# A change to a kernel

A Trainium2 kernel in raw Bass. Each change is traced through the code before it is run; then its result is given, and at the end why.

## The inputs

From the reference program:

~~~python
D_MODEL = 1024
BATCH = 1
SEQ = 256
DEPTH = 2
CHUNK = 64
N_MIXERS = 2
MIX_WIDTH = D_MODEL // 2
SGU_CHUNK = 128
SGU_HEADS = 4
SGU_HEAD_DIM = MIX_WIDTH // SGU_HEADS
CONV_WIDTH = 3
N_MEM = 256
XA_HEADS = 4
XA_HEAD_DIM = MIX_WIDTH // XA_HEADS
N_EXPERTS = 16
N_GROUPS = 4
GROUP_SIZE = N_EXPERTS // N_GROUPS
TOP_K = 2
D_EXPERT = D_MODEL // 2
N_A = (DEPTH + 1) // 2
N_B = DEPTH // 2
ALPHA = (2 * DEPTH) ** 0.25
BETA = (8 * DEPTH) ** -0.25
LN_EPS = 1e-5
H_A = 8
NOPE = 64
ROPE_D = 32
V_A = 64
Q_LORA = 256
KV_LORA = 128
W_A = H_A * V_A
H_B = 8
HD_B = 64
W_B = H_B * HD_B
H_C = 8
HD_C = 64
W_C = H_C * HD_C
DECAY_LORA = 64
AAA_LORA = 64
MV_LORA = 32
SHIFT_COLS = 3 * W_C + DECAY_LORA + AAA_LORA
ROPE_THETA = 10000.0
Q_BLOCK = 128
RWKV_DECAY_SCALE = 0.606531
GN_EPS = 64e-5
EPS = 1e-6
NEG_INF = -1e30
IN_SIZES = (Q_LORA, KV_LORA, ROPE_D, W_A,
            W_B, W_B, W_B, H_B, W_B,
            SHIFT_COLS, W_C,
            3 * D_MODEL)
IN_COLS = sum(IN_SIZES)
def setup_inputs(seed=0):
    out = dict(first_inputs(seed))
    for name, value in second_inputs(seed + 1).items():
        if name != "x":
            out[name + "_2"] = value
    return out
def setup_inputs(seed=0):
    import zlib
    import numpy as np
    out = dict(_drawn_inputs(seed))
    spreads = {}
    factors = {'sgu_ln_g': 3.352,
     'sgu_b': 2.82,
     'mla_qa_g_2': 8.0,
     'mla_kva_g_2': 8.0,
     'mla_q_g_2': 8.0,
     'mla_knope_g_2': 8.0,
     'mla_krope_g_2': 8.0,
     'fox_q_g_2': 8.0,
     'fox_k_g_2': 8.0,
     'rwkv_k_k_2': 4.502,
     'rwkv_lnx_g_2': 6.327,
     'rwkv_lnx_b_2': 6.379}
    for name, (base, spread) in spreads.items():
        noise = np.random.default_rng([zlib.crc32(name.encode()), seed]).standard_normal(out[name].shape)
        drawn = base * np.exp(spread * noise) if base else spread * noise
        out[name] = __import__('jax').numpy.asarray(drawn.astype(out[name].dtype))
    for name, factor in factors.items():
        out[name] = (out[name] * factor).astype(out[name].dtype)
    return out
~~~

## The kernel

This version passes the check below. Parts that the changes do not touch are left out, as marked.

~~~python
import concourse.bass as bass
from concourse import mybir
from contextlib import ExitStack
P = 128
T = 256
TT = T // P
D = 1024
KD = D // P
MIX = 512
KM = MIX // P
NHX = 4
XSCALE = P ** -0.5
NE, NG, GS = 16, 4, 4
F = 512
DEPTH = 2
ALPHA = (2 * DEPTH) ** 0.25
LN_EPS, RMS_EPS, GN_EPS = 1e-5, 1e-6, 64e-5
NH = 8
HC = 64
NOPE, ROPE, QK = 64, 32, 96
HALF = ROPE // 2
FOXK = 66
LAT = 416
CH = 64
DECAY = -0.606531
# ... lines 26 to 33 stand in the diff
C_ID, C_STRICT, C_INCL, C_BLOCK, C_TRI, C_ONES, C_ALPHA, C_LEV = [P * n for n in range(8)]
LEVELS = 6
C_CAUSAL = C_LEV + LEVELS * P
C_SCAN = C_CAUSAL + 3 * P
C_SGU = C_SCAN + 4 * P
C_COS = C_SGU + P
# ... lines 40 to 46 stand in the diff
W0, A0, KK, KA, RK, V0 = range(6)
R_SGUG, R_SGUB, R_SGUBIAS, R_RB = 0, MIX, 2 * MIX, 3 * MIX
NROWA = R_RB + NE
ROWS = {}
NROWS = 0
for _name, _n in (("norm", D), ("qa", 256), ("kva", 128), ("q", QK), ("kn", NOPE), ("kr", ROPE), ("fq", HC),
                  ("fk", HC), ("bf", NH), ("lg", MIX), ("lb", MIX)):
    ROWS[_name] = (NROWS, _n)
    NROWS += _n
def two_blocks(nc, x0, x0T, memT0, sguT, wfirst0, wfirst1, wmoe, wsecond, wff, lora, rw, consts, colp, rowa, lnrows, rows2, out):
# ... lines 57 to 59 left out
    AX = mybir.AxisListType.X
    MUL, ADD, SUB, MAX, MIN = ALU.mult, ALU.add, ALU.subtract, ALU.max, ALU.min
    ctx = ExitStack()
    with ctx:
        def sb(name, n):
            return ctx.enter_context(nc.sbuf_tensor(name, [P, n], f32))[:, :]
        semaphores = {}
        def sem(name):
            if name not in semaphores:
                semaphores[name] = ctx.enter_context(nc.semaphore(name))
            return semaphores[name]
        def v3(ap, a):
            return ap.rearrange("p (a b) -> p a b", a=a)
        def v4(ap, a, b):
            return ap.rearrange("p (a b c) -> p a b c", a=a, b=b)
        ring = sb("ring", RING * SLOT)
        cst = sb("cst", NCONST)
        col = sb("col", NCOLP)
        x_nat = v3(sb("x_nat", TT * D), TT)
        y_nat = v3(sb("y_nat", TT * D), TT)
        xT = v3(sb("xT", KD * T), KD)
# ... lines 81 to 87 stand in the diff
            def __init__(self, at=0):
                self.at = at
            def __call__(self, *shape):
                n = 1
                for s in shape:
                    n *= s
                ap = arena[:, self.at:self.at + n]
                self.at += n
                assert self.at <= ARENA, self.at
                if len(shape) == 2:
                    return v3(ap, shape[0])
                if len(shape) == 3:
                    return v4(ap, shape[0], shape[1])
                return ap
        def bc(ap, *shape):
            return ap.to_broadcast(list(shape))
        def mat(c):
            return cst[:, c:c + P]
        def mat4(c):
            return bc(mat(c).unsqueeze(1), P, 4, P)
        ident = mat(C_ID)
        def per_channel(ap, n):
            return bc(ap.unsqueeze(2), P, ap.shape[1], n)
        def per_column(ap, n):
            return bc(ap.unsqueeze(1), P, n, ap.shape[1])
        S_BN, S_MV, S_VAR, S_RSTD = small[:, 0:24], small[:, 24:28], small[:, 28:60], small[:, 60:92]
        S_MX, S_NM, S_SUM, S_RS = small[:, 92:108], small[:, 108:124], small[:, 124:140], small[:, 140:156]
# ... lines 115 to 136 stand in the diff
        rlT, klT, vlT = sh[:, 0:4, :], sh[:, 4:8, :], sh[:, 8:12, :]
        lora_sb = c2(1152)
        wup, vdown, vup = lora_sb[:, 0:512], v3(lora_sb[:, 512:640], 4), lora_sb[:, 640:1152]
        wff_sb = c2(KD, NH)
        oT = c2(4, T)
        vfirst = c2(4, T)
        merged = y_nat
        base2 = c2.at
        ca = Carve(base2)
# ... lines 146 to 169 left out
        def flat2(ap):
            return ap.rearrange("p a b -> p (a b)")
# ... lines 172 to 187 left out
        bank_full = [sem(f"bank_full{b}") for b in range(8)]
        bank_free = [sem(f"bank_free{b}") for b in range(8)]
        dve_step, act_step = sem("dve_step"), sem("act_step")
# ... lines 191 to 194 left out
            def next(self, name):
                self.seen[name] = self.seen.get(name, 0) + 1
                return self.seen[name]
            def sends(self, s):
                first = 1 if s in bank_free else 0
                self.sent[s.name] = self.sent.get(s.name, first) + 1
                self.last, self.value = s, self.sent[s.name]
                return 1
        class TensorCounts(Counts):
# ... lines 204 to 209 left out
            def reuse(self, b):
                self.uses[b] += 1
                return self.uses[b]
            def used(self, b):
                return self.uses[b] + 1
            def close(self):
                if self.open:
# ... lines 217 to 223 stand in the diff
            def load(src, width):
                nonlocal n
                if n >= RING:
                    sp.wait_ge(sem("ring_free"), n - RING + 1)
                s = n % RING
                sp.dma_start(ring[:, s * SLOT:s * SLOT + width], src).then_inc(sem(f"ring_full{s}"), 16)
                n += 1
            sp.dma_start(x_nat, x0).then_inc(sem("x_loaded"), 16)
            for i in range(DEPTH):
                at = 0
# ... lines 234 to 246 stand in the diff
                    load(wsecond[l, :, at:at + width], width)
                    at += width
            sp.wait_ge(sem("x_ready"), 2 * DEPTH + DEPTH)
            sp.dma_start(out, x_nat).then_inc(sem("out_stored"), 16)
            sp.wait_ge(sem("out_stored"), 16)
        @block.gpsimd
        def _(pool):
            pool.dma_start(cst, consts).then_inc(sem("cst_loaded"), 16)
            pool.dma_start(xT, x0T).then_inc(sem("xT_loaded"), 16)
            pool.dma_start(memT, memT0).then_inc(sem("memT_loaded"), 16)
            pool.dma_start(col, colp).then_inc(sem("par_loaded"), 16)
            pool.dma_start(sgw, sguT).then_inc(sem("par_loaded"), 16)
            pool.dma_start(rowa_sb, rowa[0, :].partition_broadcast(P)).then_inc(sem("par_loaded"), 16)
            pool.dma_start(rwt, rw).then_inc(sem("par_loaded"), 16)
            for n in range(2 * DEPTH):
                if n:
                    pool.wait_ge(sem("x_ready"), n)
                pool.dma_start(rows[:, 0:2 * D], lnrows[n, :].partition_broadcast(P)).then_inc(sem("rows_loaded"), 16)
            for l in range(DEPTH):
                pool.wait_ge(sem("x_ready"), 2 * DEPTH + l)
                pool.dma_start(rows, rows2[l, :].partition_broadcast(P)).then_inc(sem("rows_loaded"), 16)
                pool.dma_start(lora_sb, lora[l, :, :]).then_inc(sem("lora_loaded"), 16)
                pool.dma_start(wff_sb, wff[l, :, :, :]).then_inc(sem("lora_loaded"), 16)
        @block.tensor
        def _(pe_eng):
            pe = TensorCounts()
            def mark(ins, full):
                if full is not None:
                    ins.then_inc(bank_full[full], 1)
                elif pe.pending:
                    pe.pending -= 1
                    ins.then_inc(sem("ring_free"), 1)
            def mm(o, lhsT, rhs, start=True, stop=True, full=None, loose=False):
                mark(nc.tensor.matmul(o, lhsT, rhs, start=start, stop=stop, skip_group_check=loose), full)
            def tr(o, i, full=None):
                mark(nc.tensor.transpose(o, i, ident), full)
# ... lines 283 to 288 left out
            def transpose_tokens(src):
                for g, b in enumerate((0, 5, 1, 6)):
                    tt, half = g // 2, g % 2
                    pe_eng.wait_ge(bank_free[b], pe.reuse(b))
# ... lines 293 to 322 left out
            for i in range(DEPTH):
# ... lines 324 to 358 left out
                for h in range(NHX):
                    pe_eng.wait_ge(sem("p_ready"), pe.next("p_ready"))
                    b = 5 + h % 3
                    pe_eng.wait_ge(bank_free[b], pe.reuse(b))
# ... lines 363 to 368 left out
                    pe_eng.wait_ge(bank_free[4], pe.reuse(4))
# ... lines 370 to 383 left out
                transpose_tokens(x_nat)
                if i == 0:
                    pe_eng.wait_ge(sem("par_loaded"), 64)
                pe_eng.wait_ge(bank_free[5], pe.reuse(5))
                bank = banks[5]
                for tt in range(TT):
# ... lines 390 to 451 stand in the diff
                    for g in range(4):
                        tt, hg = g // 2, g % 2
                        pe_eng.wait_ge(bank_free[bs[g]], pe.reuse(bs[g]))
                        bank = banks[bs[g]]
                        for h in range(4):
                            tr(bank[0:kdim, h * P:(h + 1) * P], src[:, tt, hg * 4 + h, 0:kdim], full=bs[g] if h == 3 else None)
# ... lines 458 to 464 left out
            def scores(kdim):
                for h in range(NH):
                    b = h % NDB
                    pe_eng.wait_ge(bank_free[b], pe.reuse(b))
# ... lines 469 to 471 left out
            def apply(vn):
                for h in range(NH):
# ... lines 474 to 476 left out
                    pe_eng.wait_ge(bank_free[b], pe.reuse(b))
# ... lines 478 to 715 left out
        def _(act_eng):
            act = Counts()
            act.shifts = 0
            def copy_out(o, b, bank_ap, func=ACT.Copy):
                act_eng.wait_ge(bank_full[b], act.next(("full", b)))
                nc.scalar.activation(o, bank_ap, func).then_inc(bank_free[b], act.sends(bank_free[b]))
# ... lines 722 to 729 left out
            for i in range(DEPTH):
# ... lines 731 to 734 left out
                if i == 0:
# ... lines 736 to 738 left out
                    act_eng.wait_ge(bank_full[5], act.next(("full", 5)))
                    nc.scalar.activation(vv[:, 1, :], banks[5][:, :], ACT.Gelu).then_inc(bank_free[5], act.sends(bank_free[5]))
                    act_eng.wait_ge(act.last, act.value)
                    nc.scalar.activation(S_MARK[:, 0:1], vv[:, 1, 0:1], ACT.Copy).then_inc(sem("gelu_done"), act.sends(sem("gelu_done")))
                    roots(2)
                else:
# ... lines 745 to 748 left out
                    act_eng.wait_ge(act.last, act.value)
                    nc.scalar.activation(S_MARK[:, 0:1], cgT[:, 3, 0:1], ACT.Copy).then_inc(sem("gelu_done"), act.sends(sem("gelu_done")))
                for h in range(NHX):
                    act_eng.wait_ge(sem("max_ready"), act.next("max_ready"))
                    for tt in range(TT):
                        ins = nc.scalar.activation(xsc[:, h, tt, :], xsc[:, h, tt, :], ACT.Exp, bias=S_NM[:, h * TT + tt:h * TT + tt + 1],
                                                   scale=XSCALE, accum_out=S_SUM[:, h * TT + tt:h * TT + tt + 1])
                    ins.then_inc(sem("exp_done"), act.sends(sem("exp_done")))
                for h in range(NHX):
                    b = 5 + h % 3
                    copy_out(xPT[:, h, :, :], b, v3(banks[b][:, :], 2))
                roots(2)
                turned_x()
                act_eng.wait_ge(bank_full[5], act.next(("full", 5)))
# ... lines 763 to 778 stand in the diff
                    act_shift(5 + m, 2)
            def act_shift(b, tiles):
                if act.shifts:
                    act_eng.wait_ge(sem("shift_done"), act.next("shift_done"))
                act.shifts += 1
                act_eng.wait_ge(bank_full[b], act.next(("full", b)))
                nc.scalar.activation(pcol[:, 0:tiles, 1:T + 1], v3(banks[b][:, 0:tiles * T], tiles), ACT.Copy).then_inc(bank_free[b], act.sends(bank_free[b]))
                act_eng.wait_ge(act.last, act.value)
                nc.scalar.activation(S_MARK[:, 0:1], pcol[:, tiles - 1, T:T + 1], ACT.Copy).then_inc(sem("shift_in"), act.sends(sem("shift_in")))
# ... lines 788 to 794 left out
            def softmax():
                for half in range(2):
                    act_eng.wait_ge(sem("max_ready"), act.next("max_ready"))
                    for h in range(4):
                        for tt in range(TT):
                            at = half * 8 + tt * 4 + h
                            span = Pm[:, half * 4 + h, 0:P] if tt == 0 else Pm[:, half * 4 + h, P:3 * P]
                            ins = nc.scalar.activation(span, span, ACT.Exp, bias=S_NM[:, at:at + 1], accum_out=S_SUM[:, at:at + 1])
                    ins.then_inc(sem("exp_done"), act.sends(sem("exp_done")))
# ... lines 804 to 877 left out
        def _(dve_eng):
# ... lines 879 to 882 left out
            def copy_out(o, b, bank_ap):
                dve_eng.wait_ge(bank_full[b], dve.next(("full", b)))
                v.tensor_copy(o, bank_ap).then_inc(bank_free[b], dve.sends(bank_free[b]))
# ... lines 886 to 919 left out
            for i in range(DEPTH):
# ... lines 921 to 982 left out
                v.tensor_tensor(v3(S_SEL, TT), v3(S_SC, TT), per_column(rowa_sb[:, R_RB:R_RB + NE], TT), ADD).then_inc(dve_step, dve.sends(dve_step))
                dve_eng.wait_ge(dve.last, dve.value)
                pairs = v3(S_BIG[:, 0:48], TT * NG)
                v.tensor_tensor(pairs[:, :, 0:3], sel4[:, :, 1:4], bc(sel4[:, :, 0:1], P, TT * NG, 3), ADD).then_inc(dve_step, dve.sends(dve_step))
                v.tensor_tensor(pairs[:, :, 3:5], sel4[:, :, 2:4], bc(sel4[:, :, 1:2], P, TT * NG, 2), ADD).then_inc(dve_step, dve.sends(dve_step))
                v.tensor_tensor(pairs[:, :, 5:6], sel4[:, :, 3:4], sel4[:, :, 2:3], ADD).then_inc(dve_step, dve.sends(dve_step))
                dve_eng.wait_ge(dve.last, dve.value)
                v.tensor_reduce(S_GSC, pairs, AX, MAX).then_inc(dve_step, dve.sends(dve_step))
                dve_eng.wait_ge(dve.last, dve.value)
                def ranks(vals, a, dst):
                    other = bc(vals.unsqueeze(2), P, a, GS, GS)
                    own = bc(vals.unsqueeze(3), P, a, GS, GS)
                    n = a * GS * GS
                    gt, eq = S_BIG[:, 0:n], S_BIG2[:, 0:n]
                    v.tensor_tensor(v4(gt, a, GS), other, own, ALU.is_gt).then_inc(dve_step, dve.sends(dve_step))
                    v.tensor_tensor(v4(eq, a, GS), other, own, ALU.is_equal).then_inc(dve_step, dve.sends(dve_step))
                    dve_eng.wait_ge(dve.last, dve.value)
                    v.tensor_tensor(v3(eq, a), v3(eq, a), per_column(cst[:, C_TIE:C_TIE + GS * GS], a), MUL).then_inc(dve_step, dve.sends(dve_step))
                    dve_eng.wait_ge(dve.last, dve.value)
                    v.tensor_tensor(gt, gt, eq, ADD).then_inc(dve_step, dve.sends(dve_step))
                    dve_eng.wait_ge(dve.last, dve.value)
# ... lines 1004 to 1034 stand in the diff
            dve_eng.wait_ge(dve.last, dve.value)
            def squares(src, a, n, dst):
                s = v3(sq[:, 0:a * n], a)
                v.tensor_tensor(s, src, src, MUL).then_inc(dve_step, dve.sends(dve_step))
                dve_eng.wait_ge(dve.last, dve.value)
                v.tensor_reduce(dst, s, AX, ADD).then_inc(dve_step, dve.sends(dve_step))
            def mean_eps(at, n, width, eps, last):
                ins = v.tensor_scalar(S_VAR[:, at:at + n], S_VAR[:, at:at + n], 1.0 / width, eps, MUL, ADD)
                if last:
                    ins.then_inc(sem("var_ready"), dve.sends(sem("var_ready")))
                else:
                    ins.then_inc(dve_step, dve.sends(dve_step))
            def scaled(view, r, gain, a, n):
                v.tensor_tensor(view, view, per_channel(r, n), MUL).then_inc(dve_step, dve.sends(dve_step))
                dve_eng.wait_ge(dve.last, dve.value)
                v.tensor_tensor(view, view, per_column(gain, a), MUL).then_inc(dve_step, dve.sends(dve_step))
# ... lines 1051 to 1068 left out
            def shift(l, first, tiles):
# ... lines 1070 to 1072 left out
                for m in range(tiles):
                    mu = 12 + l * CP_LAYER + first + m
                    ins = v.scalar_tensor_tensor(sh[:, first + m, :], dcol[:, m, :], col[:, mu:mu + 1], pcol[:, m, 1:T + 1], MUL, ADD)
# ... lines 1076 to 1082 left out
            def softmax(scale):
                for half in range(2):
# ... lines 1085 to 1089 left out
                    hs, at = slice(4 * half, 4 * half + 4), 8 * half
# ... lines 1091 to 1094 left out
            def normalise():
                for half in range(2):
                    hs, at = slice(4 * half, 4 * half + 4), 8 * half
# ... lines 1098 to 1106 left out
            def merge(first):
                dve_eng.wait_ge(sem("sgm_ready"), dve.next("sgm_ready"))
                for n in range(2):
                    for tt in range(TT):
                        b = n + 2 * tt
                        dve_eng.wait_ge(bank_full[b], dve.next(("full", b)))
                        half = slice(n * 512, (n + 1) * 512)
# ... lines 1114 to 1118 left out
            for l in range(DEPTH):
# ... lines 1120 to 1126 left out
                for tt in range(TT):
                    ins = v.scalar_tensor_tensor(y_nat[:, tt, :], x_nat[:, tt, :], S_RSTD[:, tt:tt + 1], rowv("norm"), MUL, MUL)
# ... lines 1129 to 1243 left out
                for tt in range(TT):
# ... lines 1245 to 1331 left out
                    for c in chunks:
                        g = 2 * tt + c
                        if g:
                            shape = [64, 4, 2, HC]
# ... lines 1336 to 1379 left out
                for n in range(2):
                    for tt in range(TT):
                        b = n + 2 * tt
                        dve_eng.wait_ge(bank_full[b], dve.next(("full", b)))
                        half = slice(n * 512, (n + 1) * 512)
                        v.tensor_tensor(x_nat[:, tt, half], x_nat[:, tt, half], banks[b][:, :], ADD).then_inc(bank_free[b], dve.sends(bank_free[b]))
                dve_eng.wait_ge(dve.last, dve.value)
                v.tensor_copy(S_BIG[:, 0:1], x_nat[:, 1, D - 1:D]).then_inc(sem("x_ready"), dve.sends(sem("x_ready")))
def constants():
# ... lines 1389 to 1405 left out
    c[:, C_SCAN:C_SCAN + 4 * P] = np.arange(4 * P)[None, :] % CH != 0
    c[:, C_SGU:C_SGU + P] = t // CH >= i // CH
    inv = np.float32(10000.0) ** (-np.arange(0, ROPE, 2, dtype=np.float32) / ROPE)
    ang = np.arange(T, dtype=np.float32)[:, None] * inv[None, :].astype(np.float32)
    for at, f in ((C_COS, np.cos), (C_SIN, np.sin)):
        c[:, at:at + TT * HALF] = f(ang).reshape(TT, P, HALF).transpose(1, 0, 2).reshape(P, -1)
    for j in range(4):
        for m in range(2):
# ... lines 1414 to 1419 stand in the diff
    import concourse.bacc as bacc
    from concourse import mybir
    from concourse.bass_utils import run_bass_kernel_spmd
    a = {k: np.asarray(v) for k, v in inputs.items()}
    def tiles(w):
        k, n = w.shape
        return w.reshape(k // P, P, n).transpose(1, 0, 2).reshape(P, -1)
    def cut(w, edges):
        return [tiles(w[:, lo:hi]) for lo, hi in zip(edges[:-1], edges[1:])]
    def chan(w):
        return w.reshape(-1, P).T
    def cat(parts):
        return np.ascontiguousarray(np.concatenate(parts, axis=1))
# ... lines 1433 to 1443 stand in the diff
    colp = [a["conv_w"][0].reshape(3, 4, P).transpose(2, 1, 0).reshape(P, 12)]
    for l in range(DEPTH):
        w = a["w_in_2"][l]
        def c(lo, n=MIX):
# ... lines 1448 to 1464 left out
    tokens = a["x"][0]
# ... lines 1466 to 1482 left out
~~~

## The check

Each version is built for the chip and then run in the instruction-level simulator with its race detector on. The run must end, and the outputs must be finite and agree with the reference within bounds. A version can fail by a data race, a semaphore race, a deadlock, NaN or inf, wrong values, a read of memory that it has not written, or a refusal by the build. The simulator fills memory that was never written with NaN and refuses most reads of bytes that still belong to an earlier tile.

## Change 1, to the kernel above

~~~diff
--- before.py
+++ after.py
@@ -26,8 +26,10 @@
 SLOT = 4096
 RING = 4
 PER_EXPERT = 3
-PAIRS = NE * TT + 1
-EPB = 4
+HSIGS = NE + 1
+GSIGS = NG + 1
+GROUP_SLOTS = (("gate", 0), ("up", 0), ("gate", 1), ("up", 1), ("down", 0), ("gate", 2), ("up", 2), ("down", 1),
+               ("gate", 3), ("up", 3), ("down", 2), ("down", 3))
 NDB = 5
 LOADS_FIRST = [[SLOT] * 7, [SLOT] * 8]
 LOADS_SECOND = ([KD * LAT, SLOT, 1536, 1024, SLOT, SLOT, SLOT, SLOT, SLOT, SLOT, SLOT, KD * P] + [SLOT] * 12)
@@ -40,7 +42,8 @@
 C_SIN = C_COS + TT * HALF
 C_SEL = C_SIN + TT * HALF
 C_TIE = C_SEL + 4 * NH
-NCONST = C_TIE + GS * GS
+C_IOTA = C_TIE + GS * GS
+NCONST = C_IOTA + T
 CP_CONV = 0
 CP_LAYER = 13 + 6 * 4
 NCOLP = 12 + DEPTH * CP_LAYER
@@ -81,7 +84,7 @@
         rows = sb("rows", NROWS)
         rwt = v3(sb("rwt", KD * NE), KD)
         small = sb("small", 640)
-        ARENA = 24200
+        ARENA = 23950
         arena = sb("arena", ARENA)
         banks = [ctx.enter_context(nc.psum_tensor(f"bank{b}", [P, 512], f32)) for b in range(8)]
         class Carve:
@@ -115,22 +118,34 @@
         S_SC, S_SEL, S_COMB = small[:, 160:192], small[:, 192:224], small[:, 224:256]
         S_GSC, S_GRANK, S_RANK = small[:, 256:264], small[:, 264:272], small[:, 272:304]
         S_BIG, S_BIG2 = small[:, 304:432], small[:, 432:560]
+        S_KEY, S_C4, S_CG, S_CNT = small[:, 560:568], small[:, 568:576], small[:, 576:592], small[:, 592:596]
+        S_CGS, S_KMAX = small[:, 596:600], small[:, 604:606]
+        spill_info = ctx.enter_context(nc.sbuf_tensor("spill_info", [P, 2], mybir.dt.int32))[:, :]
         S_MARK = small[:, 600:604]
         c1 = Carve()
         memT = c1(KD, T)
-        qT, kT = c1(4, T), c1(4, T)
-        vmem = c1(TT, MIX)
+        rowa_sb = c1(NROWA)
+        kT, vmem = c1(4, T), c1(TT, MIX)
+        base1 = c1.at
+        qT = c1(4, T)
         catT = c1(KD, T)
         uT = c1(4, T)
         vv = c1(TT, MIX)
         cgT, tmpT = c1(4, T), c1(4, T)
         hpad = c1(4, T + 2)
         sgw = c1(4, P)
-        rowa_sb = c1(NROWA)
         xsc, xPT = c1(NHX, TT, T), c1(NHX, TT, T)
-        sg, hh = c1(TT, F), c1(TT, F)
-        hT = c1(TT, KM, P)
         bgT = uT
+        ce = Carve(base1)
+        xg = ce(NG, KD, P)
+        og = ce(NG, D)
+        og_spill = ce(D)
+        pick = ce(TT, NG, P)
+        put = ce(TT, NG, P)
+        put_spill = ce(TT, P)
+        sg, hh = ce(F), ce(F)
+        hT = ce(2, KM, P)
+        spill_w = ce(SLOT)
         c2 = Carve()
         gates = c2(2, 4, T)
         sh = c2(13, T)
@@ -217,7 +232,7 @@
                     self.pending += 1
                     self.open = False
         block = ctx.enter_context(nc.Block())
-        per_body = EPB * PER_EXPERT
+        per_body = GS * PER_EXPERT
         @block.sync
         def _(sp):
             n = 0
@@ -234,13 +249,21 @@
                 for width in LOADS_FIRST[i]:
                     load((wfirst0, wfirst1)[i][:, at:at + width], width)
                     at += width
-                with sp.Fori(0, NE // EPB) as j:
+                with sp.Fori(0, NG) as j:
                     for s in range(per_body):
                         sp.wait_ge(sem("ring_free"), j * per_body + (n + s - RING + 1))
                         r = (n + s) % RING
                         sp.dma_start(ring[:, r * SLOT:(r + 1) * SLOT],
                                      wmoe[i, j, s, :, :]).then_inc(sem(f"ring_full{r}"), 16)
                 n += NE * PER_EXPERT
+                sp.wait_ge(sem("spill_known"), i + 1)
+                spilt = sp.value_load(spill_info[0:1, 0:1], min_val=0, max_val=NG)
+                group = sp.value_load(spill_info[0:1, 1:2], min_val=0, max_val=NG - 1)
+                with sp.If(spilt > 0):
+                    for s in range(per_body):
+                        if s:
+                            sp.wait_ge(sem(f"spill{i}_ring_free"), s)
+                        sp.dma_start(spill_w, wmoe[i, bass.ds(group, 1), s, :, :]).then_inc(sem(f"spill{i}_ring_full"), 16)
             for l in range(DEPTH):
                 at = 0
                 for width in LOADS_SECOND:
@@ -390,62 +413,131 @@
                     for k in range(KD):
                         mm(bank[:, tt * NE:(tt + 1) * NE], xT[:, k, tt * P:(tt + 1) * P], rwt[:, k, :],
                            start=k == 0, stop=k == KD - 1, full=5 if tt and k == KD - 1 else None)
+                pe_eng.wait_ge(sem("group_ready"), pe.next("group_ready"))
+                pe_eng.wait_ge(bank_free[0], pe.reuse(0))
+                bank = banks[0]
+                chosen = [S_GRANK[:, tt * NG:(tt + 1) * NG] for tt in range(TT)]
+                mm(bank[:, 0:NG], mat(C_TRI), chosen[0])
+                for at, second in ((NG, C_TRI), (2 * NG, C_ONES)):
+                    mm(bank[:, at:at + NG], mat(C_ONES), chosen[0], stop=False)
+                    mm(bank[:, at:at + NG], mat(second), chosen[1], start=False, full=0 if at > NG else None)
+                pe_eng.wait_ge(sem("slots_ready"), pe.next("slots_ready"))
+                for k, b in enumerate((0, 5, 1, 6, 2, 7, 3, 5)):
+                    pe_eng.wait_ge(bank_free[b], pe.reuse(b))
+                    for tt in range(TT):
+                        mm(banks[b][:, :], x_nat[:, tt, k * P:(k + 1) * P], pick[:, tt, :, :], start=tt == 0, stop=tt == 1,
+                           full=b if tt else None)
+                for tt in range(TT):
+                    b = 6 + tt
+                    pe_eng.wait_ge(bank_free[b], pe.reuse(b))
+                    for g in range(NG):
+                        tr(banks[b][:, g * P:(g + 1) * P], pick[:, tt, g, :], full=b if g == NG - 1 else None)
+                pe_eng.wait_ge(sem("comb_ready"), pe.next("comb_ready"))
+                pe_eng.wait_ge(bank_free[4], pe.reuse(4))
+                for g in range(NG):
+                    for tt in range(TT):
+                        mm(banks[4][:, g * GS:(g + 1) * GS], pick[:, tt, g, :], S_C4[:, tt * GS:(tt + 1) * GS],
+                           start=tt == 0, stop=tt == 1, full=4 if tt and g == NG - 1 else None)
+                pe_eng.wait_ge(sem("spill_known"), i + 1)
+                spilt = pe_eng.value_load(spill_info[0:1, 0:1], min_val=0, max_val=NG)
                 for b in range(8):
                     pe_eng.wait_ge(bank_free[b], pe.used(b))
-                for b in range(4):
-                    pe_eng.wait_ge(bank_free[b], pe.reuse(b))
-                    mm(banks[b][:, :], mat(C_ALPHA), x_nat[:, b // 2, (b % 2) * 512:(b % 2 + 1) * 512], stop=False, loose=True)
                 base = pe.slots
-                with pe_eng.Fori(0, NE // EPB) as j:
-                    def expert_slot(s, kt):
+                def group_products(kind, j, layer, slot_ready, tokens):
+                    one = j * GS + (HSIGS * layer + 1)
+                    turned = j * GS + NE * layer
+                    def gate(e):
+                        w = slot_ready(GROUP_SLOTS.index(("gate", e)), KD)
+                        pe_eng.wait_ge(sem(kind + "silu_done"), one + e)
+                        for k in range(KD):
+                            ins = nc.tensor.matmul(banks[5][:, :], tokens(k), w[:, k, :], start=k == 0, stop=k == KD - 1)
+                            if e == 1 and k == 0:
+                                ins.then_inc(sem(kind + "ring_free"), 1)
+                        ins.then_inc(sem(kind + "gate_full"), 1)
+                    def up(e):
+                        w = slot_ready(GROUP_SLOTS.index(("up", e)), KD)
+                        pe_eng.wait_ge(sem(kind + "h_ready"), one + e)
+                        for k in range(KD):
+                            ins = nc.tensor.matmul(banks[4][:, :], tokens(k), w[:, k, :], start=k == 0, stop=k == KD - 1)
+                            if e == 0 and k == 0:
+                                ins.then_inc(sem(kind + "ring_free"), 1)
+                        ins.then_inc(sem(kind + "up_full"), 1)
+                    def turn(e):
+                        pe_eng.wait_ge(sem(kind + "h_ready"), one + (e + 1))
+                        for k in range(KM):
+                            ins = nc.tensor.transpose(banks[6][:, k * P:(k + 1) * P], hh[:, k * P:(k + 1) * P], ident)
+                            if e < GS - 1 and k == 0:
+                                ins.then_inc(sem(kind + "ring_free"), 1)
+                        ins.then_inc(sem(kind + "hT_full"), 1)
+                    def down(e, n):
+                        if n == 0:
+                            down.w = slot_ready(GROUP_SLOTS.index(("down", e)), KM)
+                            pe_eng.wait_ge(sem(kind + "hT_ready"), turned + (e + 1))
+                        if e == 0:
+                            if n == 0:
+                                pe_eng.wait_ge(sem(kind + "og0_ready"), j + (GSIGS * layer + 1))
+                            else:
+                                pe_eng.wait_ge(sem(kind + "og1_ready"), j + (GSIGS * layer + 1))
+                        for k in range(KM):
+                            ins = nc.tensor.matmul(banks[(7, 3)[n]][:, :], hT[:, e % 2, k, :], down.w[:, k, n * 512:(n + 1) * 512],
+                                                   start=e == 0 and k == 0, stop=e == GS - 1 and k == KM - 1)
+                            if n == 0 and k == 0 and e < GS - 1:
+                                ins.then_inc(sem(kind + "ring_free"), 1)
+                        if n == 1:
+                            ins.then_inc(sem(kind + "ring_free"), 1)
+                        elif e == GS - 1:
+                            ins.then_inc(sem(kind + "down_full"), 1)
+                    gate(0)
+                    up(0)
+                    for e in range(1, GS):
+                        gate(e)
+                        turn(e - 1)
+                        up(e)
+                        down(e - 1, 0)
+                        if e == GS - 1:
+                            turn(e)
+                        down(e - 1, 1)
+                    down(GS - 1, 0)
+                    down(GS - 1, 1)
+                with pe_eng.Fori(0, NG) as j:
+                    def ring_slot(s, kt):
                         n = base + s
                         pe_eng.wait_ge(sem(f"ring_full{n % RING}"), j * (16 * per_body // RING) + 16 * (n // RING + 1))
                         return v3(ring[:, (n % RING) * SLOT:(n % RING + 1) * SLOT], kt)
-                    for e in range(EPB):
-                        pair = j * (EPB * TT) + (PAIRS * i + 1 + TT * e)
-                        def gate(tt):
-                            pe_eng.wait_ge(sem("silu_done"), pair + tt)
-                            for k in range(KD):
-                                ins = nc.tensor.matmul(banks[5][:, :], xT[:, k, tt * P:(tt + 1) * P], wg[:, k, :],
-                                                       start=k == 0, stop=k == KD - 1)
-                            ins.then_inc(sem("gate_full"), 1)
-                        def up(tt):
-                            pe_eng.wait_ge(sem("h_ready"), pair + tt)
-                            for k in range(KD):
-                                ins = nc.tensor.matmul(banks[4][:, :], xT[:, k, tt * P:(tt + 1) * P], wu[:, k, :],
-                                                       start=k == 0, stop=k == KD - 1)
-                            ins.then_inc(sem("up_full"), 1)
-                        def turn(tt):
-                            pe_eng.wait_ge(sem("h_ready"), pair + (tt + 1))
-                            for k in range(KM):
-                                ins = nc.tensor.transpose(banks[6 + tt][:, k * P:(k + 1) * P], hh[:, tt, k * P:(k + 1) * P], ident)
-                                if k == 0 and tt == 0:
-                                    ins.then_inc(sem("ring_free"), 1)
-                            ins.then_inc(sem("hT_full"), 1)
-                        def down(tt, n):
-                            if n == 0:
-                                pe_eng.wait_ge(sem("hT_ready"), pair + (tt - i))
-                            for k in range(KM):
-                                ins = nc.tensor.matmul(banks[2 * tt + n][:, :], hT[:, tt, k, :], wd[:, k, n * 512:(n + 1) * 512],
-                                                       start=False, stop=True, skip_group_check=True)
-                                if tt == 0 and n == 0 and k == 0:
-                                    ins.then_inc(sem("ring_free"), 1)
-                            if tt == 1 and n == 1:
-                                ins.then_inc(sem("ring_free"), 1)
-                        wg = expert_slot(3 * e, KD)
-                        gate(0)
-                        wu = expert_slot(3 * e + 1, KD)
-                        up(0)
-                        gate(1)
-                        turn(0)
-                        up(1)
-                        wd = expert_slot(3 * e + 2, KM)
-                        down(0, 0)
-                        turn(1)
-                        down(0, 1)
-                        down(1, 0)
-                        down(1, 1)
+                    xg_flat = xg.rearrange("p g k t -> p (g k t)")
+                    group_products("", j, i, ring_slot, lambda k: xg_flat[:, bass.ds(j * (KD * P) + k * P, P)])
                 pe.slots += NE * PER_EXPERT
+                with pe_eng.If(spilt > 0):
+                    kind = f"spill{i}_"
+                    pe_eng.wait_ge(sem(kind + "slots_ready"), 1)
+                    for k in range(KD):
+                        for tt in range(TT):
+                            nc.tensor.matmul(banks[4 + k // 4][:, (k % 4) * P:(k % 4 + 1) * P], x_nat[:, tt, k * P:(k + 1) * P],
+                                             pick[:, tt, 0, :], start=tt == 0, stop=tt == 1)
+                    for tt in range(TT):
+                        nc.tensor.matmul(banks[6][:, 0:GS], pick[:, tt, 0, :], S_C4[:, tt * GS:(tt + 1) * GS], start=tt == 0, stop=tt == 1)
+                    for tt in range(TT):
+                        ins = nc.tensor.transpose(banks[7][:, tt * P:(tt + 1) * P], pick[:, tt, 0, :], ident)
+                    ins.then_inc(sem(kind + "gathered"), 1)
+                    pe_eng.wait_ge(sem(kind + "tokens_ready"), 1)
+                    def spill_slot(s, kt):
+                        pe_eng.wait_ge(sem(f"spill{i}_ring_full"), 16 * (s + 1))
+                        return v3(spill_w, kt)
+                    group_products(kind, 0, 0, spill_slot, lambda k: xg[:, 0, k, :])
+                    pe_eng.wait_ge(sem(kind + "og0_ready"), 2)
+                    pe_eng.wait_ge(sem(kind + "og1_ready"), 2)
+                pe_eng.wait_ge(sem("og0_ready"), GSIGS * (i + 1))
+                pe_eng.wait_ge(sem("og1_ready"), GSIGS * (i + 1))
+                for b in range(4):
+                    pe_eng.wait_ge(bank_free[b], pe.reuse(b))
+                    for g in range(NG - 1):
+                        mm(banks[b][:, :], put[:, b // 2, g, :], og[:, g, (b % 2) * 512:(b % 2 + 1) * 512], start=g == 0, stop=False, loose=True)
+                with pe_eng.If(spilt > 0):
+                    for b in range(4):
+                        nc.tensor.matmul(banks[b][:, :], put_spill[:, b // 2, :], og_spill[:, (b % 2) * 512:(b % 2 + 1) * 512],
+                                         start=False, stop=False, skip_group_check=True)
+                for b in range(4):
+                    mm(banks[b][:, :], put[:, b // 2, NG - 1, :], og[:, NG - 1, (b % 2) * 512:(b % 2 + 1) * 512], start=False, full=b, loose=True)
             def turn_qk(kdim):
                 pe_eng.wait_ge(sem("qk_ready"), pe.next("qk_ready"))
                 for src, bs in ((qn, (0, 1, 5, 6)), (kn, (2, 3, 7, 5))):
@@ -763,16 +855,43 @@
                 nc.scalar.activation(S_SC, banks[5][:, 0:TT * NE], ACT.Sigmoid).then_inc(bank_free[5], act.sends(bank_free[5]))
                 act_eng.wait_ge(act.last, act.value)
                 nc.scalar.activation(S_MARK[:, 1:2], S_SC[:, 0:1], ACT.Copy).then_inc(sem("scores_ready"), act.sends(sem("scores_ready")))
+                for k, b in ((1, 5), (3, 6), (5, 7), (7, 5)):
+                    copy_out(xg[:, :, k, :], b, v3(banks[b][:, :], NG))
+                for tt in range(TT):
+                    copy_out(put[:, tt, :, :], 6 + tt, v3(banks[6 + tt][:, :], NG))
+                act_eng.wait_ge(sem("spill_known"), i + 1)
+                spilt = act_eng.value_load(spill_info[0:1, 0:1], min_val=0, max_val=NG)
                 nc.scalar.activation(S_MARK[:, 2:3], S_SC[:, 0:1], ACT.Silu).then_inc(sem("silu_done"), 1)
-                with act_eng.Fori(0, NE // EPB) as j:
-                    for e in range(EPB):
-                        pair = j * (EPB * TT) + (NE * TT * i + TT * e)
-                        for tt in range(TT):
-                            act_eng.wait_ge(sem("gate_full"), pair + (tt + 1))
-                            nc.scalar.activation(sg[:, tt, :], banks[5][:, :], ACT.Silu).then_inc(sem("silu_done"), 1)
-                        for tt in range(TT):
-                            act_eng.wait_ge(sem("hT_full"), pair + (tt + 1))
-                            nc.scalar.activation(hT[:, tt, :, :], v3(banks[6 + tt][:, :], KM), ACT.Copy).then_inc(sem("hT_ready"), 1)
+                nc.scalar.activation(S_MARK[:, 3:4], S_SC[:, 0:1], ACT.Copy).then_inc(sem("og0_ready"), 1)
+                def group_gates(kind, j, layer, sums):
+                    before = j * GS + NE * layer
+                    def silu(e):
+                        act_eng.wait_ge(sem(kind + "gate_full"), before + (e + 1))
+                        act_eng.wait_ge(sem(kind + "h_ready"), before + (layer + 1 + e))
+                        nc.scalar.activation(sg, banks[5][:, :], ACT.Silu).then_inc(sem(kind + "silu_done"), 1)
+                    def turned(e):
+                        act_eng.wait_ge(sem(kind + "hT_full"), before + (e + 1))
+                        nc.scalar.activation(hT[:, e % 2, :, :], v3(banks[6][:, :], KM), ACT.Copy).then_inc(sem(kind + "hT_ready"), 1)
+                    silu(0)
+                    for e in range(1, GS):
+                        silu(e)
+                        turned(e - 1)
+                    turned(GS - 1)
+                    act_eng.wait_ge(sem(kind + "down_full"), j + (NG * layer + 1))
+                    nc.scalar.activation(sums, banks[7][:, :], ACT.Copy).then_inc(sem(kind + "og0_ready"), 1)
+                og_flat = flat2(og)
+                with act_eng.Fori(0, NG) as j:
+                    group_gates("", j, i, og_flat[:, bass.ds(j * D, 512)])
+                with act_eng.If(spilt > 0):
+                    kind = f"spill{i}_"
+                    act_eng.wait_ge(sem(kind + "gathered"), 1)
+                    for half in range(2):
+                        nc.scalar.activation(xg[:, 0, 4 * half:4 * half + 4, :], v3(banks[4 + half][:, :], 4), ACT.Copy).then_inc(sem(kind + "copied"), 1)
+                    nc.scalar.activation(S_CGS, banks[6][:, 0:GS], ACT.Copy).then_inc(sem(kind + "copied"), 1)
+                    nc.scalar.activation(S_MARK[:, 2:3], S_SC[:, 0:1], ACT.Silu).then_inc(sem(kind + "silu_done"), 1)
+                    nc.scalar.activation(S_MARK[:, 3:4], S_SC[:, 0:1], ACT.Copy).then_inc(sem(kind + "og0_ready"), 1)
+                    nc.scalar.activation(put_spill, v3(banks[7][:, 0:T], TT), ACT.Copy).then_inc(sem(kind + "tokens_ready"), 1)
+                    group_gates(kind, 0, 0, og_spill[:, 0:512])
                 roots(2)
             def shifted_in(n):
                 for m in range(2):
@@ -1004,31 +1123,68 @@
                     v.tensor_reduce(dst, v3(gt, a * GS), AX, ADD).then_inc(dve_step, dve.sends(dve_step))
                     dve_eng.wait_ge(dve.last, dve.value)
                 ranks(v3(S_GSC, TT), TT, S_GRANK)
+                v.tensor_scalar(S_GRANK, S_GRANK, 0.5, None, ALU.is_lt).then_inc(sem("group_ready"), dve.sends(sem("group_ready")))
                 ranks(sel4, TT * NG, S_RANK)
-                v.tensor_scalar(S_GRANK, S_GRANK, 0.5, None, ALU.is_lt).then_inc(dve_step, dve.sends(dve_step))
                 v.tensor_scalar(S_RANK, S_RANK, 1.5, None, ALU.is_lt).then_inc(dve_step, dve.sends(dve_step))
-                dve_eng.wait_ge(dve.last, dve.value)
+                dve_eng.wait_ge(bank_full[0], dve.next(("full", 0)))
+                v.tensor_tensor(S_KEY, banks[0][:, 0:TT * NG], S_GRANK, MUL).then_inc(dve_step, dve.sends(dve_step))
+                v.tensor_scalar(S_CNT, banks[0][:, TT * NG:TT * NG + NG], P + 0.5, None, ALU.is_gt).then_inc(bank_free[0], dve.sends(bank_free[0]))
+                dve_eng.wait_ge(dve.last, dve.value)
+                v.tensor_tensor(pick.rearrange("p a g t -> p (a g) t"), per_column(cst[:, C_IOTA:C_IOTA + P], TT * NG), per_channel(S_KEY, P),
+                                ALU.is_equal).then_inc(sem("slots_ready"), dve.sends(sem("slots_ready")))
                 v.tensor_tensor(v3(S_RANK, TT * NG), v3(S_RANK, TT * NG), per_channel(S_GRANK, GS), MUL).then_inc(dve_step, dve.sends(dve_step))
                 dve_eng.wait_ge(dve.last, dve.value)
                 v.tensor_tensor(S_COMB, S_SC, S_RANK, MUL).then_inc(dve_step, dve.sends(dve_step))
                 dve_eng.wait_ge(dve.last, dve.value)
-                v.tensor_reduce(S_RS[:, 0:TT], v3(S_COMB, TT), AX, ADD).then_inc(dve_step, dve.sends(dve_step))
+                v.tensor_reduce(v3(S_C4, TT), v4(S_COMB, TT, NG).rearrange("p a g e -> p a e g"), AX, ADD).then_inc(dve_step, dve.sends(dve_step))
+                dve_eng.wait_ge(dve.last, dve.value)
+                v.tensor_reduce(S_RS[:, 0:TT], v3(S_C4, TT), AX, ADD).then_inc(dve_step, dve.sends(dve_step))
                 dve_eng.wait_ge(dve.last, dve.value)
                 v.reciprocal(S_RS[:, 0:TT], S_RS[:, 0:TT]).then_inc(dve_step, dve.sends(dve_step))
                 dve_eng.wait_ge(dve.last, dve.value)
-                v.tensor_tensor(v3(S_COMB, TT), v3(S_COMB, TT), per_channel(S_RS[:, 0:TT], NE), MUL).then_inc(sem("h_ready"), 1)
-                dve_eng.wait_ge(sem("h_ready"), PAIRS * i + 1)
-                with dve_eng.Fori(0, NE // EPB) as j:
-                    for e in range(EPB):
-                        for tt in range(TT):
-                            pair = j * (EPB * TT) + (NE * TT * i + TT * e + tt + 1)
-                            dve_eng.wait_ge(sem("up_full"), pair)
-                            dve_eng.wait_ge(sem("silu_done"), pair + (i + 1))
-                            v.scalar_tensor_tensor(hh[:, tt, :], banks[4][:, :], S_COMB[:, bass.ds(j * EPB + (tt * NE + e), 1)], sg[:, tt, :],
-                                                   MUL, MUL).then_inc(sem("h_ready"), 1)
-                dve_eng.wait_ge(sem("ring_free"), sum(len(LOADS_FIRST[k]) for k in range(i + 1)) + NE * PER_EXPERT * (i + 1))
+                v.tensor_tensor(v3(S_C4, TT), v3(S_C4, TT), per_channel(S_RS[:, 0:TT], GS), MUL).then_inc(sem("comb_ready"), dve.sends(sem("comb_ready")))
+                v.tensor_tensor(S_CNT, S_CNT, cst[:, C_IOTA:C_IOTA + NG], MUL).then_inc(dve_step, dve.sends(dve_step))
+                dve_eng.wait_ge(dve.last, dve.value)
+                v.tensor_reduce(S_CNT[:, 0:1], S_CNT, AX, ADD).then_inc(dve_step, dve.sends(dve_step))
+                dve_eng.wait_ge(dve.last, dve.value)
+                v.tensor_copy(spill_info[:, 0:1], S_CNT[:, 0:1]).then_inc(dve_step, dve.sends(dve_step))
+                v.tensor_scalar(S_CNT[:, 1:2], S_CNT[:, 0:1], -1.0, 0.0, ADD, MAX).then_inc(dve_step, dve.sends(dve_step))
+                dve_eng.wait_ge(dve.last, dve.value)
+                v.tensor_copy(spill_info[:, 1:2], S_CNT[:, 1:2]).then_inc(sem("spill_known"), dve.sends(sem("spill_known")))
+                for k, b in ((0, 0), (2, 1), (4, 2), (6, 3)):
+                    copy_out(xg[:, :, k, :], b, v3(banks[b][:, :], NG))
+                copy_out(S_CG, 4, banks[4][:, 0:NE])
+                dve_eng.wait_ge(dve.last, dve.value)
+                v.tensor_copy(S_BIG[:, 0:1], S_CG[:, 0:1]).then_inc(sem("h_ready"), 1)
+                v.tensor_copy(S_BIG[:, 0:1], S_CG[:, 0:1]).then_inc(sem("og1_ready"), 1)
+                dve_eng.wait_ge(sem("spill_known"), i + 1)
+                spilt = dve_eng.value_load(spill_info[0:1, 0:1], min_val=0, max_val=NG)
+                def group_sums(kind, j, layer, used, weight, sums):
+                    before = j * GS + NE * layer
+                    for e in range(GS):
+                        dve_eng.wait_ge(sem(kind + "up_full"), before + (e + 1))
+                        dve_eng.wait_ge(sem(kind + "silu_done"), before + (layer + 2 + e))
+                        v.scalar_tensor_tensor(hh, banks[4][:, :], weight(e), sg, MUL, MUL).then_inc(sem(kind + "h_ready"), 1)
+                    dve_eng.wait_ge(sem(kind + "ring_free"), j * per_body + used)
+                    v.tensor_copy(sums, banks[3][:, :]).then_inc(sem(kind + "og1_ready"), 1)
+                slots_before = sum(len(LOADS_FIRST[k]) for k in range(i + 1)) + NE * PER_EXPERT * i
+                og_flat = flat2(og)
+                with dve_eng.Fori(0, NG) as j:
+                    group_sums("", j, i, slots_before + per_body, lambda e: S_CG[:, bass.ds(j * GS + e, 1)], og_flat[:, bass.ds(j * D + 512, 512)])
+                with dve_eng.If(spilt > 0):
+                    kind = f"spill{i}_"
+                    v.tensor_reduce(S_KMAX, v3(S_KEY, TT), AX, MAX).then_inc(sem(kind + "places"), 1)
+                    dve_eng.wait_ge(sem(kind + "places"), 1)
+                    v.tensor_tensor(pick[:, :, 0, :], per_column(cst[:, C_IOTA + P:C_IOTA + T], TT), per_channel(S_KMAX, P),
+                                    ALU.is_equal).then_inc(sem(kind + "slots_ready"), 1)
+                    v.tensor_copy(S_BIG[:, 0:1], S_KEY[:, 0:1]).then_inc(sem(kind + "h_ready"), 1)
+                    v.tensor_copy(S_BIG[:, 0:1], S_KEY[:, 0:1]).then_inc(sem(kind + "og1_ready"), 1)
+                    dve_eng.wait_ge(sem(kind + "copied"), 3)
+                    group_sums(kind, 0, 0, per_body, lambda e: S_CGS[:, e:e + 1], og_spill[:, 512:D])
                 for b in range(4):
-                    v.tensor_copy(y_nat[:, b // 2, (b % 2) * 512:(b % 2 + 1) * 512], banks[b][:, :]).then_inc(bank_free[b], dve.sends(bank_free[b]))
+                    half = slice((b % 2) * 512, (b % 2 + 1) * 512)
+                    dve_eng.wait_ge(bank_full[b], dve.next(("full", b)))
+                    v.scalar_tensor_tensor(y_nat[:, b // 2, half], x_nat[:, b // 2, half], ALPHA, banks[b][:, :], MUL, ADD).then_inc(bank_free[b], dve.sends(bank_free[b]))
                 dve_eng.wait_ge(dve.last, dve.value)
                 dve_eng.wait_ge(sem("rows_loaded"), 16 * (2 * i + 2))
                 layer_norm(y_nat, x_nat, rows[:, 0:D], rows[:, D:2 * D], "x_ready")
@@ -1414,6 +1570,7 @@
             c[64 * m:64 * m + 64, C_SEL + j * NH + 2 * j + m] = 1
     own, other = np.arange(GS)[:, None], np.arange(GS)[None, :]
     c[:, C_TIE:C_TIE + GS * GS] = (other < own).reshape(1, -1)
+    c[:, C_IOTA:C_IOTA + T] = np.arange(1, T + 1)[None, :]
     return c
 def kernel(**inputs):
     import numpy as np
@@ -1433,11 +1590,10 @@
     halves, half3, half4 = (0, 512, 1024), (0, 512, 1024, 1536), (0, 512, 1024, 1536, 2048)
     first = [cat(cut(a["w_kv"][i], halves) + cut(w, e) + cut(a["w_out"][i], halves))
              for i, (w, e) in enumerate(((a["w_in_a"][0], half3), (a["w_in_b"][0], half4)))]
-    moe = np.empty((DEPTH, NE, PER_EXPERT, P, SLOT), np.float32)
-    for s, name, k in ((0, "w_gate", KD), (1, "w_up", KD), (2, "w_down", KM)):
-        w = a[name]
-        moe[:, :, s] = w.reshape(DEPTH, NE, k, P, w.shape[-1]).transpose(0, 1, 3, 2, 4).reshape(DEPTH, NE, P, SLOT)
-    moe = moe.reshape(DEPTH, NE // EPB, EPB * PER_EXPERT, P, SLOT)
+    moe = np.empty((DEPTH, NG, GS * PER_EXPERT, P, SLOT), np.float32)
+    for s, (name, e) in enumerate(GROUP_SLOTS):
+        w = a["w_" + name][:, e::GS]
+        moe[:, :, s] = w.reshape(DEPTH, NG, -1, P, w.shape[-1]).transpose(0, 1, 3, 2, 4).reshape(DEPTH, NG, P, SLOT)
     at = np.cumsum([0, LAT, MIX, MIX, MIX, MIX, NH, MIX, MIX, MIX, MIX, 128, MIX])
     c_lat, c_ga, c_fq, c_fk, c_fv, c_ff, c_gb, c_r, c_k, c_v, c_wa, c_gc, c_mg = at
     second, ff, lora, cols, rows2 = [], [], [], [], []
~~~

### Trace

1. Hunks in order.
- Constants: EPB and PAIRS go; HSIGS=17, GSIGS=5 and GROUP_SLOTS (12 slots) arrive.
- cst gains C_IOTA (256 columns); ARENA goes from 24200 to 23950.
- small gains S_KEY..S_KMAX, and int32 spill_info is new. The c1 carve is reordered, and a `ce` carve starts at base1.
- SP: four bodies of 12 slots, then `spill_known`, two register loads and an If with spill loads.
- PE: prefix counts in bank 0, gathers, transposes of pick, weights in bank 4, group products (banks 3-7), a spill If, a scatter into banks 0-3.
- ACT: xg/put copies, silu, hT, lower og halves.
- DVE: pick, S_C4, spill_info, hh, upper og halves, final residual.
- Host: iota row, weights in slot order.

2. Space. NCONST is 2800+256=3056. Words: ring 16384, cst 3056, col 86, x_nat/y_nat/xT 6144, rows 2760, rwt 128, small 640, arena 23950, spill_info 2. The sum is 53150, or 212600 bytes. Usable space is about 212,800 bytes. Padding to 32 bytes adds 40. It fits by about 200 bytes.

3. Carve. memT 0-2048, rowa_sb to 3600, kT to 4624, vmem to 5648 = base1. ce: xg to 9744, og to 13840, og_spill to 14864, pick to 15888, put to 16912, put_spill to 17168, sg/hh to 18192, hT to 19216, spill_w to 23312, below 23950. Overlaid c1 tiles are qT, catT, uT, vv, cgT, tmpT, hpad (12816-13848), sgw (13848-14360), xsc, xPT. Their layer 0 uses precede the router, whose scores come from the transposed new x. The sguT mask belongs to the first layer only, so sgw looks spent. Does hpad's zero border survive into layer 1? og covers hpad up to 13840. The line that zeros hpad is left out, so this stays open. The reach of c2 under 23950 is also left out.

4. Prefix counts. `mm(bank[:, 0:NG], mat(C_TRI), chosen[0])`, then ONES plus TRI into columns 4-8, then ONES plus ONES into 8-12. Each accumulation pair finishes before the next start clears the bank's bits, so the rule in the Trainium skill's PSUM page on two open groups is respected. PE waits `group_ready`, incremented by the S_GRANK threshold; DVE's read waits bank_full[0], which follows that. C_TRI's body is left out; inclusive ranks fit an iota starting at 1. Unchosen tokens get key 0 and match nothing.

5. Gather. Banks (0,5,1,6,2,7,3,5) for k=0..7. ACT takes k=1,3,5,7 from 5,6,7,5; DVE takes k=0,2,4,6 from 0,1,2,3. The second bank 5 use waits on reuse, satisfied by ACT's k=1 copy. Then put from 6 and 7, in order. Can DVE block PE at `comb_ready`? DVE sends it before its copies, and PE needs only earlier frees of 0-3. It closes. The rhs is [P,4,128] against a [P,512] output: 512 contiguous elements each, one bank.

6. Weights. S_COMB is reduced over g by `"p a g e -> p a e g"` to 2x4. Bank 4 column g*4+e holds the weight for slot and expert; DVE uses `S_CG[:, bass.ds(j * GS + e, 1)]`. The indices match.

7. Main loop, PE order: gate0, up0; gate1, turn0, up1, down(0,0), down(0,1); gate2, turn1, up2, down(1,·); gate3, turn2, up3, down(2,0), turn3, down(2,1), down(3,0), down(3,1). ring_free increments: up0, gate1, turn0, down(0,0), down(0,1), turn1, down(1,0), down(1,1), turn2, down(2,0), down(2,1), down(3,1), twelve in all. They free g0,u0,g1,u1,d0,g2,u2,d1,g3,u3,d2,d3, exactly the slot order. With RING=4, up0 needs slot 1 while slot 0 is held: no cycle.

8. Values. Layer 0, j=0: gate(e) waits silu_done 1+e; the primer gives 1. silu(e) waits h_ready 1+e. DVE waits silu_done 2+e. j=2: gate(0) waits 9 = 1+8. Layer 1, j=3, e=3: gate waits 12+18+3=33; 17+1+15=33 at that moment. og waits: j+5i+1, giving 9 at the last group of layer 1; primers and copies give 5+1+3=9. DVE's ring_free: layer 0, j=0 needs 7+12=19; layer 1, j=0 needs 15+48+12=75. All agree.

9. Single buffers. hh: DVE waits up_full(e), issued after turn(e-1); the tensor engine completes matmuls in program order. sg: ACT waits the preceding h_ready. Bank 6: turn(e) follows down(e-1,0), which waited hT_ready. hT parity: turn(2) follows down(0,1), turn(3) follows down(1,1). Banks 7 and 3: og0_ready and og1_ready guard down(0,0) and down(0,1). Bank 3 is copied after ring_free's twelfth increment. All close.

10. Spill branch. `sp.wait_ge(sem(f"spill{i}_ring_free"), s)` at s=1 needs 1 before slot 1 enters the one buffer spill_w. PE: gate(0) increments ring_free only for `e == 1`; the first increment sits in up(0), after `slot_ready(1)` waits spill_ring_full ≥ 32. Each waits for the other: the taken branch hangs. Is it taken? S_CNT needs a group with more than 128 of 256 tokens, each token choosing one of four groups. The mean is 64, and the factor table names no router weight or bias. A spill is unlikely but not excluded, since the draws are left out.

11. Spill bookkeeping. At most one group can exceed 128, so the sum of iota flags is 0..4, within `max_val=NG`. Each reader waits `spill_known` i+1 before its value_load. The layer 1 rewrite of spill_info follows layer 0's loads through ring_full for SP and the silu/hT handshakes for ACT and PE.

12. Neighbours. DVE writes S_BIG[:,0:1] twice in a row with no wait, both copies of the same value. The Trainium skill says the next DVE op normally does not start until the pipe empties, and its stale cases are reads after writes. Neither copy feeds a read. A strict detector could object; that is a residual risk. S_KEY's read by pick follows a wait on a later DVE increment in the same FIFO.

13. Scatter. PE waits og0/og1 ≥ 5(i+1), then put[slot, token] times og, with start at g=0 and the last group marking full=b. No ring slot is pending there, so mm sends no stray ring_free. DVE waits bank_full and adds ALPHA·x_nat, replacing the removed C_ALPHA matmul. Host `w[:, e::GS]` gives expert 4g+e, matching slot and weight order.

14. Weighing. The only fault proven is the spill hang, conditional on a very uneven routing. After it come hpad's unseen zeroing and the doubled S_BIG write. The riskiest ordinary access, single-buffered hh against turn(e-1), closes by `up_full`. The version is forecast to pass, with no spill expected in the checked inputs.

Verdict before the run: it passes the check (chance of passing: 64 in 100).

### Result

The version was refused by the build.

~~~text
AssertionError: a register-held lhsT / LDWEIGHTS address is not supported with float32 operands
  line 293, in two_blocks: @block.tensor
  line 508, in _: group_products("", j, i, ring_slot, lambda k: xg_flat[:, bass.ds(j * (KD * P) + k * P, P)])
  line 490, in group_products: gate(0)
  line 453, in gate: ins = nc.tensor.matmul(banks[5][:, :], tokens(k), w[:, k, :], start=k == 0, stop=k == KD - 1)
~~~

## Trying a fix

The message refuses a float32 stationary operand whose address is held in a register. Its last frame is `gate`, where `tokens(k)` is lhsT. The lambda passed for the main loop returns `xg_flat[:, bass.ds(j * (KD * P) + k * P, P)]`, and `j` is the variable of `pe_eng.Fori(0, NG)`. The change set this off: the old loop took lhsT from `xT` at fixed columns. `up` takes the same operand. A repair can give all four groups static addresses. Unrolling only the tensor engine's loop does so without a staging copy, extra space or new handshakes; semaphore totals and the other engines' loops stay. Other register-held slices printed here are not matmul operands. The patch also mends step 10's hang: with one `spill_w`, SP must wait for each slot's own last reader, `gate_full`, `up_full`, or `ring_free` after a down product.

~~~diff
--- before.py
+++ after.py
@@ -263,5 +263,7 @@
                     for s in range(per_body):
                         if s:
-                            sp.wait_ge(sem(f"spill{i}_ring_free"), s)
+                            part, e = GROUP_SLOTS[s - 1]
+                            done, count = ("ring_free", s) if part == "down" else (part + "_full", e + 1)
+                            sp.wait_ge(sem(f"spill{i}_{done}"), count)
                         sp.dma_start(spill_w, wmoe[i, bass.ds(group, 1), s, :, :]).then_inc(sem(f"spill{i}_ring_full"), 16)
             for l in range(DEPTH):
@@ -500,11 +502,10 @@
                     down(GS - 1, 0)
                     down(GS - 1, 1)
-                with pe_eng.Fori(0, NG) as j:
+                for j in range(NG):
                     def ring_slot(s, kt):
                         n = base + s
                         pe_eng.wait_ge(sem(f"ring_full{n % RING}"), j * (16 * per_body // RING) + 16 * (n // RING + 1))
                         return v3(ring[:, (n % RING) * SLOT:(n % RING + 1) * SLOT], kt)
-                    xg_flat = xg.rearrange("p g k t -> p (g k t)")
-                    group_products("", j, i, ring_slot, lambda k: xg_flat[:, bass.ds(j * (KD * P) + k * P, P)])
+                    group_products("", j, i, ring_slot, lambda k: xg[:, j, k, :])
                 pe.slots += NE * PER_EXPERT
                 with pe_eng.If(spilt > 0):
~~~

With `j` a Python integer, `xg[:, j, k, :]` is a static slice, ring slots are unchanged, and every wait value equals the loop's. The tensor stream grows by three more copies of a group body per layer. In the spill, down slots 4, 7 and 10 reach `ring_free` 5, 8 and 11, matching `s`. Risks are unseen build refusals in later engines, such as the register-held output slices, the left-out `hpad` zeroing and the repeated `S_BIG` writes. None looks likely enough to outweigh a pass. Chance of passing: 66 in 100.

The patched version failed with a data race.

~~~text
RaceCondition: Single-core race (core 0)
WRITE(small) without proper synchronization with prior op WRITE(small) which is DVE instruction #106, but this WRITE is only synchronized with DVE instructions through #105.
Prior Instruction I-7434 : DVE TensorCopy wait:S[bank_free4]>=6 out=[dt.float32@small_set+304:[[640, 128], [1, 1]]] in=[dt.float32@small_set+576:[[640, 128], [1, 1]]]  update:S[h_ready]++1
Current Instruction I-7435 : DVE TensorCopy out=[dt.float32@small_set+304:[[640, 128], [1, 1]]] in=[dt.float32@small_set+576:[[640, 128], [1, 1]]]  update:S[og1_ready]++1
~~~

### A second try, on top of the first

The build refusal is gone, so the first patch holds; the run now meets a fault it hid. The message names two DVE TensorCopy writes of `small` at word 304, which is `S_BIG[:, 0:1]`: I-7434 sends `h_ready`, I-7435 sends `og1_ready`. Both read word 576, `S_CG`. The second has no wait, and DVE is synchronised only through #105 while the first is #106. Queue order between two DVE writes of the same bytes does not satisfy the check. Step 12 named this pair but held it only a residual risk. The change's two primer copies set it off, and it repeats them from `S_KEY` in the spill branch. The repair must order the writes or separate them. Neither primer's value is used, so `S_BIG[:, 1:2]` for the `og1_ready` primers removes the overlap with no added wait; both places are mended.

~~~diff
--- before.py
+++ after.py
@@ -1158,5 +1158,5 @@
                 dve_eng.wait_ge(dve.last, dve.value)
                 v.tensor_copy(S_BIG[:, 0:1], S_CG[:, 0:1]).then_inc(sem("h_ready"), 1)
-                v.tensor_copy(S_BIG[:, 0:1], S_CG[:, 0:1]).then_inc(sem("og1_ready"), 1)
+                v.tensor_copy(S_BIG[:, 1:2], S_CG[:, 0:1]).then_inc(sem("og1_ready"), 1)
                 dve_eng.wait_ge(sem("spill_known"), i + 1)
                 spilt = dve_eng.value_load(spill_info[0:1, 0:1], min_val=0, max_val=NG)
@@ -1180,5 +1180,5 @@
                                     ALU.is_equal).then_inc(sem(kind + "slots_ready"), 1)
                     v.tensor_copy(S_BIG[:, 0:1], S_KEY[:, 0:1]).then_inc(sem(kind + "h_ready"), 1)
-                    v.tensor_copy(S_BIG[:, 0:1], S_KEY[:, 0:1]).then_inc(sem(kind + "og1_ready"), 1)
+                    v.tensor_copy(S_BIG[:, 1:2], S_KEY[:, 0:1]).then_inc(sem(kind + "og1_ready"), 1)
                     dve_eng.wait_ge(sem(kind + "copied"), 3)
                     group_sums(kind, 0, 0, per_body, lambda e: S_CGS[:, e:e + 1], og_spill[:, 512:D])
~~~

The primers now touch words 304 and 305. Earlier `S_BIG` writes were waited for. Later ones follow both primers: DVE's `silu_done` wait carries `h_ready` through the scalar engine, and its `ring_free` wait carries `og1_ready` through the tensor engine's `down(0, 1)`. No count or space changes. The main remaining risk is `hpad`, whose border `og` overwrites in layer 0 and whose zeroing is not printed; races in the first run of the group loop also remain possible. Chance of passing: 69 in 100.

The patched version passed the check.

The pass confirms that Python indices on the tensor engine and separate marker columns satisfy the build and the race detector; the patched version was not run on a chip. It cures the refusal and removes the overlapping writes, adding no wait to the ordinary path. In each pair the two primers wrote the same value and nothing reads it, so the move to `S_BIG[:, 1:2]` changes no result; it meets the race detector's rule. It gives up the tensor engine's runtime loop: each layer now carries four group bodies. Whether a spill was taken is not shown, so the new spill waits are not proven.

## Why change 1 failed

The deciding rule is the build's own: with float32 operands, `lhsT` may not have an address held in a register. `xg` is carved from `arena`, which `sb` makes `f32`, so the rule applies. Before the change, `xT[:, k, tt * P:(tt + 1) * P]` used only Python indices, and the register-held slice of `S_COMB` was a scalar operand of DVE, which the rule leaves alone.

The second rule comes from the race detector: two DVE writes to the same bytes need a wait or an explicit drain between them, or a synchronised path through another engine. Queue order is not enough for it, even when both write the same value and nobody reads it.

On a chip. The build refuses this version, so no program exists and nothing reaches a chip.

The trace in hindsight. Step 7 listed `gate` and `up` only by order, and no step examined `tokens(k)`, so the legality of an operand whose address depends on `j` was assumed. The printed code showed the `bass.ds` slice with the loop variable, its place as `lhsT`, and the float32 arena. Step 14 ranked a single-buffer reuse as the riskiest ordinary access and missed this new kind of operand.

Step 12 found the doubled `S_BIG` write and saw that a strict detector could object, but it left this as a residual risk. The second run made it a failure. A known doubt about the check that decides the verdict deserved more weight.

Step 10's circular wait is sound on paper: `up(0)` waits for 32 on the spill ring before giving the first `ring_free`, which slot 1's load needs. The first version never ran, and the patched version replaced that wait, so no run tests the finding. The space total of 212600 bytes and the slot order recount correctly.

To carry over. When a change replaces a fixed matmul operand with a slice indexed by a runtime loop variable, check which operand it is and its dtype: the build refuses a register-held `lhsT` address with float32 operands. Also give marker writes that have no wait between them separate bytes, even when their values are never read.
